# A change to a kernel

A Trainium2 kernel in raw Bass. Each change is traced through the code before it is run; then its result is given, and at the end why.

## The inputs

From the reference program:

~~~python
D_MODEL = 1024
BATCH = 1
SEQ = 1024
DEPTH = 1
DEC_BATCH = 8
DEC_SEQ = 1
PAST_LEN = 8192
PAGE_SIZE = 128
N_META = 16
MIX_WIDTH = D_MODEL
CONV_CH = MIX_WIDTH // 2
CONV_WIDTH = 3
RET_HEADS = 4
QK_DIM = (MIX_WIDTH // 2) // RET_HEADS
V_DIM = (MIX_WIDTH // 2) // RET_HEADS
RET_WIDTH = RET_HEADS * V_DIM
CHUNK = 128
D_FF = 4 * D_MODEL
ROPE_BASE = 10000.0
EPS = 1e-6
IN_WIDTHS = (CONV_CH, CONV_CH, CONV_CH, RET_HEADS * QK_DIM, RET_HEADS * QK_DIM, RET_WIDTH, RET_WIDTH)
IN_TOTAL = sum(IN_WIDTHS)
SPLITS = tuple(int(s) for s in np.cumsum(IN_WIDTHS)[:-1])
kernel_name = "hymba_conv_retention_decode_step"
_drawn_inputs = setup_inputs
def setup_inputs(seed: int = 0) -> dict:
    key = jax.random.key(seed)
    ks = jax.random.split(key, 16)
    f32 = jnp.float32
    return {
        "x_prompt": jax.random.normal(ks[0], (BATCH, SEQ, D_MODEL), f32),
        "x_sample": jax.random.normal(ks[1], (DEC_BATCH, DEC_SEQ, D_MODEL), f32),
        "cache_conv": jax.random.normal(ks[2], (DEPTH, DEC_BATCH, CONV_WIDTH - 1, CONV_CH), f32),
        "state_ret": 0.5 * jax.random.normal(ks[3], (DEPTH, DEC_BATCH, RET_HEADS, QK_DIM, V_DIM), f32),
        "meta_tokens": jax.random.normal(ks[4], (N_META, D_MODEL), f32),
        "norm_mix": 1.0 + 0.02 * jax.random.normal(ks[5], (DEPTH, D_MODEL), f32),
        "w_in": jax.random.normal(ks[6], (DEPTH, D_MODEL, IN_TOTAL), f32) * D_MODEL ** -0.5,
        "conv_w": jax.random.normal(ks[7], (DEPTH, CONV_WIDTH, CONV_CH), f32) * CONV_WIDTH ** -0.5,
        "w_out": jax.random.normal(ks[8], (DEPTH, MIX_WIDTH, D_MODEL), f32) * MIX_WIDTH ** -0.5,
        "norm_mlp": 1.0 + 0.02 * jax.random.normal(ks[9], (DEPTH, D_MODEL), f32),
        "w_up": jax.random.normal(ks[10], (DEPTH, D_MODEL, D_FF), f32) * D_MODEL ** -0.5,
        "w_down": jax.random.normal(ks[11], (DEPTH, D_FF, D_MODEL), f32) * D_FF ** -0.5,
        "norm_final": 1.0 + 0.02 * jax.random.normal(ks[12], (D_MODEL,), f32),
    }
def setup_inputs(seed=0):
    import zlib
    import numpy as np
    out = dict(_drawn_inputs(seed))
    spreads = {}
    factors = {'norm_mlp': 3.573, 'norm_final': 2.859}
    for name, (base, spread) in spreads.items():
        noise = np.random.default_rng([zlib.crc32(name.encode()), seed]).standard_normal(out[name].shape)
        drawn = base * np.exp(spread * noise) if base else spread * noise
        out[name] = __import__('jax').numpy.asarray(drawn.astype(out[name].dtype))
    for name, factor in factors.items():
        out[name] = (out[name] * factor).astype(out[name].dtype)
    return out
~~~

## The kernel

This version passes the check below. Parts that the changes do not touch are left out, as marked.

~~~python
from contextlib import ExitStack
import concourse.bass as bass
import numpy as np
from concourse import mybir
from concourse.alu_op_type import AluOpType as ALU
F32 = mybir.dt.float32
F32R = mybir.dt.float32r
ACT = mybir.ActivationFunctionType
P = 128
D = 1024
META = 16
SEQ = 1024
SAMPLES = 8
PAST = 8192
HEADS = 4
DFF = 4 * D
EPS = 1e-6
DK = 128
KT = D // P
PROMPT = META + SEQ
COLS = PROMPT + SAMPLES
XT = -(-COLS // P)
LAST = COLS - (XT - 1) * P
TAIL = PROMPT - (XT - 1) * P
# ... lines 25 to 28 left out
CH = D // 2
SCALE = float(DK) ** -0.5
U0, C0, B0, Q0, K0, V0, G0 = (4 * i for i in range(7))
GMIX, GMLP, CW, CACHE = 0, KT, 2 * KT, 2 * KT + 12
PROWS = CACHE + SAMPLES * 2 * 4
GAM, GAMP, GAMT, KDEC, KDECT = range(5)
# ... lines 35 to 40 left out
HALF = (COLS - META) // 2
TQ = HALF // 2
SEQ_OUT = [(n, l) for n in range(KT) for l in ((0, 1) if n < 4 else (1, 0))]
GROUPS = len(SEQ_OUT)
A_OP = ((0, 0), 1, (0, 1), 2, 0, (1, 1), 3)
BANK = (0, 1, 0, 1, 2, 1, 2)
STARTS = (True, True, False, False, True, False, False)
UNITS = DFF // P // 2
LASTU = UNITS - 1
BLOCKS = 8
# ... lines 51 to 58 stand in the diff
OF_STEP = (None, 1, 0, 3, 3, 2, 1)
FIRST_AT = (2, 3, 4, 6)
def cols(half):
    c0 = META + HALF * half
    return c0, c0 + HALF
# ... lines 64 to 69 left out
    return wide(t) if n < 2 else wide(t, CONV0) if n < 4 else narrow(t)
def narrow(t):
    return START[t], START[t] + TW
WARM = (7, 12)
AHEAD = {}
# ... lines 75 to 82 stand in the diff
    return P * i, min(P * i + P, COLS)
def program(nc, io):
    ctx = ExitStack()
    with ctx:
        place = [16512]
        def at(name, shape, dt, offset):
            return nc.alloc_sbuf_tensor_at(name, [P, *shape], dt, offset=offset)
# ... lines 90 to 94 left out
        def sem(name):
            return ctx.enter_context(nc.semaphore(name))
# ... lines 97 to 101 left out
        wv_hi = at("wv_hi", [KT, CH], F32R, y)
        wv_lo = at("wv_lo", [KT, CH], F32R, y + KT * CH * 4)
# ... lines 104 to 106 left out
        o = region(XT * CH * 4 + 4 * W4)
        v = at("v", [XT, CH], F32, o)
        k_rot = at("k_rot", [COLS], F32, o + XT * CH * 4)
        q_rot = at("q_rot", [COLS], F32, o + XT * CH * 4 + W4)
        cosr = at("cosr", [COLS], F32, o + XT * CH * 4 + 2 * W4)
        sinr = at("sinr", [COLS], F32, o + XT * CH * 4 + 3 * W4)
        OP = 4 * 4 * HALF
        y_hi = at("y_hi", [KT, 2, HALF], F32R, o)
# ... lines 115 to 122 left out
        x_raw = at("x_raw", [3, D], F32, t)
# ... lines 124 to 140 left out
        S = at("S", [P], F32, region(512))
# ... lines 142 to 148 left out
        small = at("small", [104], F32, region(416))
        eps = small[:, 0:1]
# ... lines 151 to 153 left out
        ssq_f, std_f, rstd_f = small[:, 96:98], small[:, 100:102], small[:, 102:104]
        c_tail = at("c_tail", [HEADS, 2 + SAMPLES], F32, region(160))
        z0 = rstd_at
        O_END = o + 4 * OP
        S_LAST = z0 + 4 * OP
        S_NEXT = S_LAST + 4 * 2 * HALF
        assert S_NEXT + 4 * HALF <= ident_at
        OP_HI = (z0, a + 2 * OP, a, y, z0 + 2 * OP, y + 2 * OP, o)
        OP_LO = (z0 + OP, a + 3 * OP, a + OP, y + OP, z0 + 3 * OP, y + 3 * OP, o + OP)
        b_hi = [at(f"b_hi{i}", [4, HALF], F32R, OP_HI[i]) for i in range(7)]
        b_lo = [at(f"b_lo{i}", [4, HALF], F32R, OP_LO[i]) for i in range(7)]
        h_sq = at("h_sq", [HALF], F32, O_END)
        ssq_h = at("ssq_h", [2, HALF], F32, S_LAST)
        r_all = at("r_all", [2, HALF], F32, S_LAST)
        b_one = at("b_one", [HALF], F32, S_NEXT)
# ... lines 169 to 173 left out
        up_s = [at(f"up_s{i}", [512], F32, p) for i, p in enumerate((S_NEXT, o2 + 12288, O_END, o2 + 12288 + 2176))]
        up_s0 = [up_s[0], at("up_f1", [512], F32, w), at("up_f2", [512], F32, w + 2048), up_s[3]]
        std_row = [at("std_row0", [2, TQ], F32, o2 + 12288), at("std_row1", [2, TQ], F32, O_END)]
        std_col = at("std_col", [12], F32, S_NEXT + 2080)
        h_in = at("h_in", [4, HALF], F32, w)
# ... lines 179 to 181 left out
        a1 = at("a1", [4, HALF], F32, o2)
# ... lines 183 to 185 left out
        m_hi = [[at(f"m_hi{p}_{j}", [2, HALF], F32R, mid_place(p, j, 0)) for j in range(7)] for p in range(2)]
        m_lo = [[at(f"m_lo{p}_{j}", [2, HALF], F32R, mid_place(p, j, 1)) for j in range(7)] for p in range(2)]
        m_raw = [[at(f"m_raw{p}_{j}", [2, HALF], F32, mid_place(p, j, 1)) for j in range(7)] for p in range(2)]
# ... lines 189 to 193 left out
            if n == 1:
                return SECOND[i]
            return FREE[(7 * (n - 2) + i) // 2] + 2048 * ((7 * (n - 2) + i) % 2)
        dn_hi = [[at(f"dn_hi{n}_{i}", [2, P], F32R, dn_place(n, i)) for i in range(7)] for n in range(4)]
        dn_lo = [[at(f"dn_lo{n}_{i}", [2, P], F32R, dn_place(n, i) + 1024) for i in range(7)] for n in range(4)]
# ... lines 199 to 205 stand in the diff
            return prm[:, GMLP + n:GMLP + n + 1]
        def acc(n, which):
            row, half = ACC[n][which]
            return hid[:, row, META + HALF * half:META + HALF * half + HALF]
        h_dram = nc.dram_tensor("h_dram", (P, KT, COLS - META), F32, kind="Internal").ap()
        s_dram = nc.dram_tensor("s_dram", (COLS - META,), F32, kind="Internal").ap()
        r_dram = nc.dram_tensor("r_dram", (COLS - META,), F32, kind="Internal").ap()
        m_dram = nc.dram_tensor("m_dram", (UNITS, P, 7, HALF), F32, kind="Internal").ap()
        pair = [ctx.enter_context(nc.psum_tensor(f"pair{i}", [P, 2, 512], F32)) for i in range(4)]
        bank = [pair[i // 2][:, i % 2, :] for i in range(8)]
        MAIN = bank[0:3]
        O_B, SC_B, KT_B, S_B, SMP_B = bank[3:8]
        XT_B = [(bank[3], bank[4]), (bank[5], bank[6])]
# ... lines 219 to 221 left out
        vs_out, state_in, vbc_in, gain_in = sem("vs_out"), sem("state_in"), sem("vbc_in"), sem("gain_in")
        state_out, S_out, conv_out = sem("state_out"), sem("S_out"), sem("conv_out")
        y_stored = [sem(f"y_stored{i}") for i in range(4)]
# ... lines 225 to 251 left out
        dn_done, dn_read = sem("dn_done"), sem("dn_read")
        mid_in, mid_high, mid_ready = [sem(f"mid_in{j}") for j in range(7)], sem("mid_high"), sem("mid_ready")
        h_back, closed, gathered = [sem(f"h_back{i}") for i in range(4)], sem("closed"), sem("gathered")
        fT_done, fsq_done, fstd_done, frstd_done, f_ready = (sem(n) for n in (
# ... lines 256 to 271 left out
        def half_bank(i):
            return bank[BANK[i]]
        def out_pair(gi):
            return pair[gi % 3 if gi < 12 else 3 if gi == 12 else (gi - 1) % 3]
        def final_bank(i):
            return pair[(3, 2, 3, 2, 3, 2, 1, 0, 3)[i]]
        def final_rows(i):
            l, c0, c1 = FINAL[i]
            return (c1 - c0) * (2 if l is None else 1)
# ... lines 281 to 284 left out
        def _(sp):
# ... lines 286 to 361 left out
            def store_row(q, j):
                which = (0, 6, 2).index(j)
# ... lines 364 to 391 left out
            def load_h(n, i):
                which = (1, 0, 3, 2)[i]
                f, l = n + 4 * (which // 2), which % 2
                if n:
                    sp.wait_ge(dn_read, 7 * (n - 1) + FIRST_AT[i])
                sp.dma_start(h_in[:, i, :], h_dram[:, f, HALF * l:HALF * l + HALF]).then_inc(h_back[i], 16)
# ... lines 398 to 426 left out
            for wi in range(NW):
                b, n = wi // 4, wi % 4
                if wi + 2 < NW:
# ... lines 430 to 436 left out
                        load_mid(7 * (b + 1) + j)
                if wi == 1:
                    store_sums(LASTU)
            sp.wait_ge(dn_done, 7 * (NW - 4))
# ... lines 441 to 456 stand in the diff
            sp.wait_ge(S_out, 16 * HEADS + 16)
        @block.gpsimd
        def _(pool):
            g = nc.gpsimd
            def gain(slot, loaded, gtile, ktiles=KT, k0=0):
                pool.wait_ge(raw_in[slot], loaded)
                wt = unit(slot, ktiles)
                gb = prm[:, gtile + k0:gtile + k0 + ktiles].unsqueeze(2).to_broadcast([P, ktiles, 1024 // ktiles])
                g.tensor_tensor(wt, wt, gb, ALU.mult).then_inc(w_gained, 1)
# ... lines 466 to 470 left out
            g.tensor_tensor(cosr[:, :], cosr[:, :], rstd_b[:, :], ALU.mult)
            g.tensor_tensor(sinr[:, :], sinr[:, :], rstd_b[:, :], ALU.mult).then_inc(rope_ready, 1)
            pool.wait_ge(w_ready, U_IN)
            g.memset(q_smp[:, :, :], 0.0).then_inc(qsmp_set, 1)
            def head(h, last):
                for n in range(INUNITS):
                    if n + 2 < INUNITS:
                        gain((n + 2) % 3, raw_loaded_in(h, n + 2), GMIX)
                    elif not last:
                        gain((n + 2) % 3, raw_loaded_in(h + 1, n + 2 - INUNITS), GMIX)
                    if n < 2:
                        for t in range(NT):
# ... lines 483 to 486 left out
                            g.tensor_tensor(dst[:, a0:a1], rot1[:, s, 0:a1 - a0], rot2[:, s, 0:a1 - a0], ALU.add).then_inc(rot_added, 1)
                    if n == 1:
# ... lines 489 to 491 left out
                        g.tensor_tensor(q_dec[:, 0:full].rearrange("p (c i) -> p c i", i=P),
                                        q_rot[:, 0:full].rearrange("p (c i) -> p c i", i=P),
                                        dec[:, bass.ds(h, 1), :].to_broadcast([P, XT - 1, P]), ALU.mult)
                        g.tensor_tensor(q_dec[:, full:full + TAIL].unsqueeze(1), q_rot[:, full:full + TAIL].unsqueeze(1),
                                        dec[:, bass.ds(h, 1), 0:TAIL], ALU.mult).then_inc(q_ready, 1)
                    if n == 2:
                        for t in range(NT):
                            pool.wait_ge(main_read, G_HEAD * h + (G_IN + NT * n + t + 1))
                            a0, a1 = unit_cols(n, t)
                            g.tensor_tensor(u_n[:, a0:a1], u_n[:, a0:a1], rstd_b[:, a0:a1], ALU.mult).then_inc(u_ready, 1)
                    if n == 4:
                        pool.wait_ge(conv_done, h + 1)
                        yc = y_raw[:, bass.ds(h, 1), META:COLS]
                        g.tensor_tensor(yc, yc, rstd_b[:, META:COLS].unsqueeze(1), ALU.mult).then_inc(gate_ready, 1)
# ... lines 506 to 508 left out
            def residual(n):
                g.tensor_tensor(hid[:, n, META:COLS], x_hi[:, n, META:COLS], x_lo[:, n, META:COLS], ALU.add).then_inc(xs_done, 1)
            def up_sum(u, i):
# ... lines 512 to 524 left out
                if i == 0:
                    g.tensor_tensor(sums[0][:, :], a21, a22, ALU.add).then_inc(up_sums, 1)
# ... lines 527 to 529 left out
                elif i == 2:
# ... lines 531 to 547 left out
            def down_sum(wi):
# ... lines 549 to 556 left out
                g.tensor_tensor(dn_s[0][:, :, :], a21, a22, ALU.add).then_inc(dn_sums, 1)
# ... lines 558 to 562 left out
            def down_low(wi, i):
                n = dn_slot(wi)
                src = dn_raw[wi % 2][:, 2 * A_OP[i][0] + A_OP[i][1], :, :] if i in (0, 2, 5) else dn_s[A_OP[i]][:, :, :]
                pool.wait_ge(dn_high, 7 * wi + i + 1)
                g.tensor_tensor(dn_lo[n][i][:, :, :], src, dn_hi[n][i][:, :, :], ALU.subtract).then_inc(dn_ready, 1)
            for wi in range(NW):
                down_sum(wi)
                for i in range(7):
# ... lines 571 to 577 stand in the diff
                    g.tensor_tensor(c, c, a1[:, n, c0:c1], ALU.add).then_inc(closed, 1)
# ... lines 579 to 594 stand in the diff
            def high(slot, dst_slot, used, dst=w_hi):
                if used is not None:
                    act.wait_ge(main_done, used)
                s.activation(dst[:, dst_slot, :], w_raw[:, slot, :], ACT.Copy).then_inc(w_high, 1)
            act.sem_inc(state_out, 16)
            act.sem_inc(S_out, 16)
            def x_high(i):
                c0, c1 = tok(i)
                for hf in range(2):
                    act.wait_ge(xT_done, 2 * i + hf + 1)
                    src = XT_B[i % 2][hf][:, :].rearrange("p (k c) -> p k c", c=P)[:, :, 0:c1 - c0]
                    s.activation(x_hi[:, 4 * hf:4 * hf + 4, c0:c1], src, ACT.Copy).then_inc(xhi_done, 1)
            for i in range(XT):
                rows = tok(i)[1] - tok(i)[0]
                if i != 1:
                    x_high(i)
                if i == 0:
# ... lines 612 to 614 left out
                    for u in range(U_IN):
                        act.wait_ge(raw_in[u], 16)
                        for k in (2 * u, 2 * u + 1):
                            ins = s.activation(wv_hi[:, k, :], unit(u, 2)[:, k % 2, :], ACT.Copy, scale=prm[:, GMIX + k:GMIX + k + 1])
                        ins.then_inc(w_high, 1)
                    x_high(1)
                act.wait_ge(x_in[i % 3], 16 * (i // 3 + 1) + 16 * (i % 3 == 0) + 16 * (i == XT - 1))
                s.activation(q_dec[0:rows, 0:D], x_raw[0:rows, i % 3, :], ACT.Square, accum_out=ssq_x[0:rows, i:i + 1]).then_inc(ssqx_done, 1)
# ... lines 623 to 625 left out
                s.activation(std_x[0:rows, i:i + 1], ssq_x[0:rows, i:i + 1], ACT.Sqrt, scale=1.0 / D, bias=eps[0:rows, :]).then_inc(stdx_done, 1)
# ... lines 627 to 629 left out
            act.dma_start(io["v_smp"], v[TAIL:LAST, XT - 1, :]).then_inc(vs_out, 16)
            def retention(h, step):
                if step:
                    c = step - 1
                    rows = P if c < XT - 1 else TAIL
                    act.wait_ge(o_done, 9 * h + c + 1)
                    s.activation(o_tok[0:rows, c, :], O_B[0:rows, 0:P], ACT.Copy)
                    s.activation(O_B[0:rows, P:2 * P], O_B[0:rows, 0:P], ACT.Square, accum_out=ms_o[0:rows, c:c + 1]).then_inc(o_read, 1)
                    act.wait_ge(o_read, 9 * h + c + 1)
                if step < XT:
                    c = step
                    rows = P if c < XT - 1 else TAIL
                    kd = KDEC if c < XT - 1 else KDECT
                    wait_alone(act, score_done, 9 * h + c + 1)
                    s.activation(k_tok[0:rows, c % 2, :], KT_B[0:rows, 0:P], ACT.Copy,
                                 scale=hsc[0:rows, bass.ds(h, 1), kd:kd + 1].rearrange("p a b -> p (a b)")).then_inc(ktok_ready, 1)
            def y_high(parts, l):
                c0, c1 = cols(l)
                for k0, k1 in parts:
                    ins = s.activation(y_hi[:, k0:k1, l, :], y_raw[:, k0:k1, c0:c1], ACT.Copy)
                ins.then_inc(yhi_done, 1)
            def head(h, last):
                for n in range(INUNITS):
# ... lines 653 to 657 left out
                    for t in range(NT):
# ... lines 659 to 661 left out
                        if j == 4:
                            act.wait_ge(rot_added, 6 * h + 3)
                            s.activation(k_smp, k_rot[:, PROMPT:COLS], ACT.Copy, scale=SCALE).then_inc(ksmp_ready, 1)
                            s.activation(v_tail[0:TAIL, :].unsqueeze(1), v[0:TAIL, XT - 1:XT, bass.ds(h * P, P)], ACT.Copy).then_inc(vtail_ready, 1)
                        if j == 5:
                            wait_alone(act, state_in, 16 * h + 16)
                            s.activation(state[:, :, :], state[:, :, :], ACT.Copy,
                                         scale=hsc[:, bass.ds(h, 1), GAM:GAM + 1].rearrange("p a b -> p (a b)")).then_inc(state_dec, 1)
# ... lines 670 to 778 left out
            def down_split(wi, i):
# ... lines 780 to 790 left out
                if i in (0, 2, 5):
                    act.wait_ge(dn_in[wi % 2], 64 * (wi // 2 + 1))
                    src = dn_raw[wi % 2][:, 2 * A_OP[i][0] + A_OP[i][1], :, :]
                else:
                    act.wait_ge(dn_sums, 4 * wi + A_OP[i] + 1)
                    src = dn_s[A_OP[i]][:, :, :]
                s.activation(dn_hi[n][i][:, :, :], src, ACT.Copy).then_inc(dn_high, 1)
            def mid_split(m):
                b, j = m // 7, m % 7
                act.wait_ge(mid_in[j], 16 * (b + 1))
                s.activation(m_hi[b % 2][j][:, :, :], m_raw[b % 2][j][:, :, :], ACT.Copy).then_inc(mid_high, 1)
            def squared(q, which):
                act.wait_ge(up_scaled, 4 * q + which + 1)
                x = (hid_half(0, 0), hid_half(6, 0), hid_half(2, 0), hid_half(3, 1))[which]
                s.activation(x, x, ACT.Square).then_inc(mid_set, 1)
# ... lines 806 to 808 left out
            for q in range(UNITS):
                for i in range(7):
                    if i == 0:
# ... lines 812 to 818 left out
                        s.activation(hid_half(0, 1).rearrange("p (t c) -> p t c", c=TQ), pair[0][:, :, 0:TQ], ACT.Copy).then_inc(s1_done, 1)
# ... lines 820 to 824 left out
                    if q == 0 and i == 2:
                        act.wait_ge(up_done, 3)
                        act.wait_ge(op_low[3], 1)
                        s.activation(hid_half(0, 0).rearrange("p (t c) -> p t c", c=TQ), pair[0][:, :, 0:TQ], ACT.Copy).then_inc(x_copied, 1)
# ... lines 829 to 847 left out
            for q, (b, n, ts) in enumerate(DN):
                for i in range(7):
# ... lines 850 to 853 left out
                    elif q < 8:
                        for wi, j in AHEAD.get(7 * q + i, ()):
                            down_split(wi, j)
                    elif q + 2 < NW:
                        down_split(q + 2, i)
                    if q == 0 and i == 3:
                        squared(LASTU, 3)
# ... lines 861 to 873 stand in the diff
            def low(slot, dst_slot, high_count, lo=w_lo, hi=w_hi):
                dve.wait_ge(w_high, high_count)
                d.tensor_tensor(lo[:, dst_slot, :], w_raw[:, slot, :], hi[:, dst_slot, :], ALU.subtract).then_inc(w_ready, 1)
            dve.sem_inc(y_ready, 3)
            d.memset(eps, EPS).then_inc(const_set, 1)
            d.memset(ones[:, :], 1.0).then_inc(const_set, 1)
            def read_v(i):
                rows = tok(i)[1] - tok(i)[0]
                gi = max(2 * i - 1, 0)
                dve.wait_ge(main_done, gi + 1)
                d.tensor_scalar(v[0:rows, i, :], MAIN[gi % 3][0:rows, :], rstd_x[0:rows, i:i + 1], None, ALU.mult).then_inc(main_read, 1)
# ... lines 885 to 889 left out
            def row_rms(i):
                rows = tok(i)[1] - tok(i)[0]
                dve.wait_ge(stdx_done, i + 1)
                d.reciprocal(rstd_x[0:rows, i:i + 1], std_x[0:rows, i:i + 1]).then_inc(rstdx_done, 1)
                dve.wait_ge(rstdx_done, i + 1)
                d.tensor_scalar(diag[0:rows, i % 2, 0:rows], ident[0:rows, 0:rows], rstd_x[0:rows, i:i + 1], None, ALU.mult).then_inc(diag_done, 1)
            dve.wait_ge(ident_in, 16)
            def x_low(i):
                c0, c1 = tok(i)
                for hf in range(2):
                    dve.wait_ge(xhi_done, 2 * i + hf + 1)
                    src = XT_B[i % 2][hf][:, :].rearrange("p (k c) -> p k c", c=P)[:, :, 0:c1 - c0]
                    d.tensor_tensor(x_lo[:, 4 * hf:4 * hf + 4, c0:c1], src, x_hi[:, 4 * hf:4 * hf + 4, c0:c1], ALU.subtract).then_inc(xlo_done, 1)
            for i in range(XT):
                if i != 1:
                    x_low(i)
                if i == 0:
                    for u in range(U_IN):
                        dve.wait_ge(w_high, u + 1)
                        for k in (2 * u, 2 * u + 1):
                            ins = d.scalar_tensor_tensor(out=wv_lo[:, k, :], in0=unit(u, 2)[:, k % 2, :], scalar=prm[:, GMIX + k:GMIX + k + 1],
                                                         in1=wv_hi[:, k, :], op0=ALU.mult, op1=ALU.subtract)
                        ins.then_inc(w_ready, 1)
# ... lines 913 to 928 left out
            def retention(h, step):
                if step:
# ... lines 931 to 936 left out
                    else:
                        dve.wait_ge(S_ready, 9 * h + c)
                        d.scalar_tensor_tensor(out=S[:, :], in0=S[:, :], scalar=hsc[:, bass.ds(h, 1), gp:gp + 1].rearrange("p a b -> p (a b)"),
                                               in1=S_B[:, 0:P], op0=ALU.mult, op1=ALU.add).then_inc(S_ready, 1)
                if step < XT:
                    c = step
                    rows = P if c < XT - 1 else TAIL
                    dve.wait_ge(score_done, 9 * h + c + 1)
                    d.tensor_tensor(s_msk[0:rows, c % 2, 0:rows].unsqueeze(1), SC_B[0:rows, 0:rows].unsqueeze(1), mask[0:rows, bass.ds(h, 1), 0:rows], ALU.mult).then_inc(masked, 1)
            def y_low(parts, l, count):
                c0, c1 = cols(l)
                dve.wait_ge(yhi_done, count)
                for k0, k1 in parts:
                    ins = d.tensor_tensor(y_lo[:, k0:k1, c0:c1], y_raw[:, k0:k1, c0:c1], y_hi[:, k0:k1, l, :], ALU.subtract)
# ... lines 951 to 1130 left out
            def split(x):
                return x.rearrange("p (t c) -> p t c", c=TQ)
# ... lines 1133 to 1163 left out
            for q in range(UNITS):
                yb, zb = pair[1][:, :, 0:TQ], pair[2][:, :, 0:TQ]
                for i in range(7):
# ... lines 1167 to 1169 left out
                    if i == 1:
                        dve.wait_ge(up_done, 7 * q + 2)
                        dve.wait_ge(s1_done, q + 1)
                        d.tensor_tensor(u2, yb, s1, ALU.add).then_inc(up_read, 1)
# ... lines 1174 to 1177 left out
                    if i == 3:
                        dve.wait_ge(up_done, 7 * q + 4)
                        d.tensor_tensor(u3, yb, s1, ALU.add).then_inc(up_read, 1)
                    if i == 4:
# ... lines 1182 to 1187 left out
                        d.tensor_tensor(b22, zb, u3, ALU.add).then_inc(up_read, 1)
                    if i == 5:
# ... lines 1190 to 1192 left out
                        d.tensor_tensor(b21, yb, s1, ALU.add).then_inc(up_read, 1)
                    if i == 6:
                        dve.wait_ge(up_done, 7 * q + 7)
                        d.tensor_tensor(b12, zb, u2, ALU.add).then_inc(up_read, 1)
# ... lines 1197 to 1207 left out
                    elif i >= 2:
                        mid_low(i - 2, 0)
                        mid_low(i - 2, 1)
                    if q == 0 and i == 3:
# ... lines 1212 to 1214 left out
                        d.reciprocal(std_col[0:86, :], std_col[0:86, :]).then_inc(rstd2_done, 1)
# ... lines 1216 to 1218 left out
                        scaled(0, 0)
                        scaled(0, 1)
                    if q == 0 and i == 6:
                        scaled(0, 2)
# ... lines 1223 to 1244 stand in the diff
                            dve.wait_ge(mid_sums, 4 * UNITS)
                        if i == 2:
                            dve.wait_ge(first_saved[LASTU % 2], stores(UNITS, LASTU % 2))
                        if i == 3:
# ... lines 1249 to 1252 left out
                    if i == 0:
                        to = split(a1[:, n, c0:c1])
                    else:
                        to = split(acc(n, OF_STEP[i])[:, c0:c1])
                    if i == 0 and b == 0:
                        d.tensor_copy(to, src).then_inc(dn_read, 1)
                    elif b == 0 and i in (1, 2, 3, 5):
                        k = (1, 2, 3, 5).index(i)
                        dve.wait_ge(h_back[k], 16 * n + 16)
                        d.tensor_tensor(to, src, split(h_in[:, k, :]), ALU.add).then_inc(dn_read, 1)
                    else:
                        if i == 4:
                            dve.wait_ge(dn_read, 7 * q + 4)
                        if q >= NW and i >= 5:
                            dve.wait_ge(closed, 3 * (q - NW + 4) + i - 4)
                        d.tensor_tensor(to, src, to, ALU.add).then_inc(dn_read, 1)
# ... lines 1269 to 1273 left out
                    if q == 1 and i < 4:
                        mid_sum(LASTU, i)
                    if b < BLOCKS - 1:
                        for back in (1, 2):
# ... lines 1278 to 1286 stand in the diff
            def three(out, pairs, waits=None, middle=None):
                for i, (sh, sl, mh, ml) in enumerate(pairs):
                    if waits and i in waits:
                        pe.wait_ge(*waits[i])
                    m_.matmul(out, sh, mh, start=i == 0, stop=False)
                    m_.matmul(out, sh, ml, start=False, stop=False)
                    ins = m_.matmul(out, sl, mh, start=False, stop=i == len(pairs) - 1)
                    if middle and i == len(pairs) // 2 - 1:
                        middle()
                return ins
            def transposes(i):
                c0, c1 = tok(i)
                rows = c1 - c0
# ... lines 1300 to 1302 left out
                for k in range(KT):
                    ins = m_.transpose(XT_B[i % 2][k // 4][:, P * (k % 4):P * (k % 4) + rows], x_raw[0:rows, i % 3, P * k:P * k + P], ident[0:rows, 0:rows])
                    if k % 4 == 3:
                        ins.then_inc(xT_done, 1)
# ... lines 1307 to 1323 left out
            def rms_columns(i):
                c0, c1 = tok(i)
                rows = c1 - c0
# ... lines 1327 to 1329 left out
                m_.matmul(MAIN[gi % 3][:, 0:rows], ones[0:rows, :], diag[0:rows, i % 2, 0:rows], start=True, stop=True).then_inc(main_done, 1)
# ... lines 1331 to 1350 left out
            def retention(h, step):
                if step:
# ... lines 1353 to 1355 left out
                    rows = TAIL if tail else P
# ... lines 1357 to 1378 left out
            def head(h, last):
                for n in range(INUNITS):
                    pe.wait_ge(w_ready, INUNITS * h + (U_IN + n + 1))
                    for t in range(NT):
# ... lines 1383 to 1398 left out
                        if j == 14:
                            pe.wait_ge(o_normed, h + 1)
                            pe.wait_ge(S_ready, 9 * h + 9)
                            for c in range(XT):
                                rows = P if c < XT - 1 else TAIL
                                dst = (SC_B, KT_B, S_B)[c // 4][:, P * (c % 4):P * (c % 4) + rows]
                                ins = m_.transpose(dst, o_tok[0:rows, c, :], ident[0:rows, 0:rows])
# ... lines 1406 to 1413 left out
            for h in range(HEADS):
                ins = m_.transpose(SMP_B[0:2 + SAMPLES, P * h:P * h + P], c_tail[:, h, :], ident[:, :])
            ins.then_inc(ctailT_done, 1)
            def out_group(gi):
# ... lines 1418 to 1430 left out
                for t in range(2):
                    for idx, k in enumerate(K_ORDER):
# ... lines 1433 to 1439 left out
                        ins = m_.matmul(to, sl, mh, start=False, stop=idx == KT - 1)
                ins.then_inc(main_done, 1)
            def row_sums(t):
# ... lines 1443 to 1446 left out
                for l in range(2):
                    ins = m_.matmul(pair[3][:, l, 0:TQ], ones[:, :], ssq_h[:, l, TQ * t:TQ * t + TQ], start=True, stop=True)
                ins.then_inc(sum_done, 1)
            for gi in range(GROUPS):
                out_group(gi)
            def product(to, shs, sls, mhs, mls, i):
                last = len(mhs) - 1
                more = not STARTS[i]
                for k in range(len(mhs)):
                    m_.matmul(to, shs[k], mhs[k], start=STARTS[i] and k == 0, stop=False, skip_group_check=more)
                    m_.matmul(to, shs[k], mls[k], start=False, stop=False, skip_group_check=more)
                    ins = m_.matmul(to, sls[k], mhs[k], start=False, stop=k == last, skip_group_check=more)
                return ins
            for q in range(UNITS):
                for i in range(7):
                    pe.wait_ge(up_ready, 7 * q + i + 1)
                    if i == 0:
                        if q == 0:
                            pe.wait_ge(h_done, GROUPS - 2)
                        elif q == 1:
# ... lines 1467 to 1469 left out
                    elif i == 2:
                        pe.wait_ge(s1_done, q + 1)
                    elif i in (1, 4) and q:
                        pe.wait_ge(up_read, 5 * q - (1 if i == 1 else 0))
                    elif i == 3:
                        pe.wait_ge(up_read, 5 * q + 1)
                    elif i >= 5:
# ... lines 1477 to 1482 left out
                            pe.wait_ge(h_done, GROUPS)
                    for t in range(2):
                        ins = product(pair[BANK[i]][:, t, 0:TQ], [up_hi[i][:, k, :] for k in range(4)], [up_lo[i][:, k, :] for k in range(4)],
                                      [b_hi[i][:, k, TQ * t:TQ * t + TQ] for k in range(4)], [b_lo[i][:, k, TQ * t:TQ * t + TQ] for k in range(4)], i)
# ... lines 1487 to 1496 stand in the diff
                elif i == 8:
# ... lines 1498 to 1504 stand in the diff
            for q, (b, n, ts) in enumerate(DN):
                wi = q if q < NW else q - 3
                for i in range(7):
                    pe.wait_ge(dn_ready, 7 * wi + i + 1)
                    pe.wait_ge(mid_ready, 14 * b + 2 * i + 2)
                    if i == 0:
                        if q:
                            pe.wait_ge(dn_read, 7 * q - 4)
                        else:
                            pe.wait_ge(up_scaled, 4 * LASTU + 1)
                    elif i in (1, 4):
                        if q:
                            pe.wait_ge(dn_read, 7 * q - (1 if i == 1 else 0))
                        else:
                            pe.wait_ge(up_read, 5 * UNITS - (1 if i == 1 else 0))
                    elif i < 4:
                        pe.wait_ge(dn_read, 7 * q + i - 1)
                    else:
# ... lines 1523 to 1534 stand in the diff
    inv = (f(1) / np.power(f(10000), np.arange(0, DK, 2, dtype=f) / f(DK))).astype(f)
    pos = np.concatenate([np.arange(PROMPT, dtype=f), np.full(SAMPLES, PAST, f)])
    ang = (pos[None, :] * inv[:, None]).astype(f)
    cos, sin = np.cos(ang).astype(f), np.sin(ang).astype(f)
# ... lines 1539 to 1543 left out
    for h, g in enumerate(gamma):
# ... lines 1545 to 1561 left out
_OUTS = {
    "y_prompt": (1, SEQ, D),
    "y_sample": (SAMPLES, 1, D),
    "new_conv_prompt": (1, 1, 2, CH),
    "new_ret_prompt": (1, 1, HEADS, DK, DK),
    "new_conv_sample": (1, SAMPLES, 2, CH),
    "new_ret_sample": (1, SAMPLES, HEADS, DK, DK),
}
def kernel(**inputs):
# ... lines 1571 to 1573 left out
    arrays, io = {}, {}
# ... lines 1575 to 1578 left out
    for name, a in arrays.items():
        io[name[:-5]] = nc.dram_tensor(name, a.shape, mybir.dt.from_np(a.dtype), kind="ExternalInput").ap()
    for name, shape in _OUTS.items():
        io[name] = nc.dram_tensor(name + "_dram", shape, F32, kind="ExternalOutput").ap()
    io["v_smp"] = nc.dram_tensor("v_smp_dram", (SAMPLES, CH), F32, kind="Internal").ap()
# ... lines 1584 to 1586 left out
~~~

## The check

Each version is built for the chip and then run in the instruction-level simulator with its race detector on. The run must end, and the outputs must be finite and agree with the reference within bounds. A version can fail by a data race, a semaphore race, a deadlock, NaN or inf, wrong values, a read of memory that it has not written, or a refusal by the build. The simulator fills memory that was never written with NaN and refuses most reads of bytes that still belong to an earlier tile. The race detector takes semaphore waits and drains, with what follows from them, as order. Queue order serves between TensorE's matmuls and transposes, except in the row-tile case below; on another engine it does not order a compute instruction's write after an earlier compute instruction's read, whatever the distance. It also counts as data races, when nothing orders them, two engines on one PSUM bank and 32-partition quadrant, reads included; two matmuls from different row tiles of one tiling mode into one bank and quadrant; and two Pool instructions in which different Q7 cores both read or both write the same 16 partitions, the cores being counted from each operand's start partition. A wait on an engine's compute instruction covers its earlier compute instructions. Most reads of SBUF or PSUM bytes last written under another tensor's name are refused, padding included.

## Change 1, to the kernel above

~~~diff
--- before.py
+++ after.py
@@ -51,8 +51,10 @@
 DN = [(b, n, (0, 1)) for b in range(BLOCKS) for n in range(4 if b < BLOCKS - 1 else 1)] + [(BLOCKS - 1, n, (t,)) for t in range(2) for n in range(1, 4)]
 ND = len(DN)
 NW = 4 * BLOCKS
-FINAL_AT = {(NW, 3): 0, (NW + 1, 0): 1, (NW + 1, 5): 2, (NW + 2, 3): 3}
-NORM_AT = {(NW + 1, 1): 0, (NW + 1, 3): 1, (NW + 2, 1): 2, (NW + 2, 6): 3}
+FINAL_AT = {(NW, 2): 0, (NW, 5): 1, (NW + 1, 2): 2, (NW + 1, 5): 3, (NW + 2, 1): 4}
+NORM_AT = {(NW, 5): (0, 0), (NW, 6): (0, 1), (NW + 1, 2): (1, 0), (NW + 1, 3): (1, 1), (NW + 1, 5): (2, 0), (NW + 1, 6): (2, 1),
+           (NW + 2, 1): (3, 0), (NW + 2, 2): (3, 1), (NW + 2, 4): (4, 0), (NW + 2, 5): (4, 1)}
+EARLY_AT = (NW + 2, 4)
 def dn_slot(wi):
     return wi - NW + 4 if wi >= NW - 2 else 1 if wi > 4 and wi % 2 else 0
 ACC = [[(4, 1), (5, 1), (6, 1), (7, 1)], [(0, 1), (7, 0), (1, 1), (2, 1)], [(0, 0), (3, 1), (1, 0), (2, 0)], [(3, 0), (4, 0), (5, 0), (6, 0)]]
@@ -75,8 +77,15 @@
 for _wi in range(5, 10):
     for _i in range(7):
         AHEAD.setdefault(min(28 + (28 * (_wi - 5) + 4 * _i) // 5 + 1, 55), []).append((_wi, _i))
-FINAL = [(l, c, c + P) for l in range(2) for c in (0, P)] + [(0, 256, 384), (None, 496, HALF), (0, 384, 496), (1, 256, 384), (1, 384, 496)]
-REST = 5
+EDGE = (0, 2 * P + 4, HALF)
+FINAL = [(l, c, c + P) for l in range(2) for c in (0, P)] + [(None, 2 * P, EDGE[1]), (0, EDGE[1], 388), (1, EDGE[1], 388), (1, 388, HALF), (0, 388, HALF)]
+REST, FIRST_LATE, LAST_TILE = 4, 5, 8
+EARLY_F, LATE_F = (0, 1, 2, 4, 5, 6), (3, 7)
+Y_FREE = {4: 1, 5: 1, 6: 1, 7: 1, 8: 3}
+def dn_cols(ts):
+    return (0, HALF) if len(ts) == 2 else (EDGE[ts[0]], EDGE[ts[0] + 1])
+def final_count(i):
+    return i + 1 + (i >= FIRST_LATE)
 def chunk_step(half):
     return half - 15 if 15 <= half <= 15 + XT else None
 def tok(i):
@@ -199,7 +208,8 @@
         gain_f = at("gain_f", [D], F32, FREE[11])
         y_out = [at(f"y_out{s}", [D], F32, FREE[(12, 13, 9, 10)[s]]) for s in range(4)]
         sq_f = at("sq_f", [2, 512], F32, S_LAST)
-        rest_f = at("rest_f", [KT, 2 * (HALF - 496)], F32, O_END)
+        ssq_p, eps_p = small[:, 98:99], small[:, 99:100]
+        rest_f = at("rest_f", [KT, 2 * (EDGE[1] - 2 * P)], F32, O_END)
         def hid_half(n, l):
             return hid[:, n, META + HALF * l:META + HALF * l + HALF]
         def gain_at(n):
@@ -441,16 +451,22 @@
             sp.dma_start(gain_f[:, :], io["norm_final"].unsqueeze(0).to_broadcast([P, D])).then_inc(gain_in, 16)
             for i, (l, c0, c1) in enumerate(FINAL):
                 sp.wait_ge(f_ready, i + 1)
-                y = y_out[i % 4]
-                if l is not None:
+                y, n = y_out[i % 4], c1 - c0
+                if l is None:
+                    for half in range(2):
+                        r0 = HALF * half + c0
+                        sp.dma_start(io["y_prompt"][0, r0:r0 + n, :], y[n * half:n * half + n, :]).then_inc(y_stored[i % 4], 16)
+                elif i == LAST_TILE:
+                    for f in range(2):
+                        sp.wait_ge(f_ready, i + 1 + f)
+                        sp.dma_start(io["y_prompt"][0, c0:c1, CH * f:CH * f + CH], y[:, CH * f:CH * f + CH]).then_inc(y_stored[i % 4], 16)
+                elif l and c1 == HALF:
+                    sp.dma_start(io["y_prompt"][0, HALF + c0:SEQ, :], y[0:n - SAMPLES, :]).then_inc(y_stored[i % 4], 16)
+                    sp.dma_start(io["y_sample"].rearrange("b s d -> (b s) d"), y[n - SAMPLES:n, :]).then_inc(y_stored[i % 4], 16)
+                else:
                     r0 = HALF * l + c0
-                    sp.dma_start(io["y_prompt"][0, r0:r0 + c1 - c0, :], y[0:c1 - c0, :]).then_inc(y_stored[i % 4], 16)
-                else:
-                    n = c1 - c0
-                    sp.dma_start(io["y_prompt"][0, c0:c1, :], y[0:n, :]).then_inc(y_stored[i % 4], 16)
-                    sp.dma_start(io["y_prompt"][0, HALF + c0:SEQ, :], y[n:2 * n - SAMPLES, :]).then_inc(y_stored[i % 4], 16)
-                    sp.dma_start(io["y_sample"].rearrange("b s d -> (b s) d"), y[2 * n - SAMPLES:2 * n, :]).then_inc(y_stored[i % 4], 16)
-            for i, count in enumerate((3, 4, 2, 2)):
+                    sp.dma_start(io["y_prompt"][0, r0:r0 + n, :], y[0:n, :]).then_inc(y_stored[i % 4], 16)
+            for i, count in enumerate((5, 2, 2, 3)):
                 sp.wait_ge(y_stored[i], 16 * count)
             sp.wait_ge(conv_out, 48)
             sp.wait_ge(state_out, 16 * HEADS + 16)
@@ -571,7 +587,7 @@
                     down_low(wi, i)
             def close(q):
                 b, n, ts = DN[q]
-                c0, c1 = TQ * ts[0], TQ * (ts[-1] + 1)
+                c0, c1 = dn_cols(ts)
                 for which, seen in ((2, 1), (1, 2), (3, 5)):
                     pool.wait_ge(dn_read, 7 * q + (seen if q >= NW else 7))
                     c = acc(n, which)[:, c0:c1]
@@ -579,16 +595,13 @@
             def gather(n):
                 for which in range(4):
                     l = which % 2
-                    g.tensor_copy(rest_f[:, n + 4 * (which // 2), 20 * l:20 * l + 20], acc(n, which)[:, 496:HALF]).then_inc(gathered, 1)
+                    g.tensor_copy(rest_f[:, n + 4 * (which // 2), 4 * l:4 * l + 4], acc(n, which)[:, 2 * P:EDGE[1]]).then_inc(gathered, 1)
             for q in range(NW - 4, ND):
                 close(q)
                 if q == NW:
-                    pool.wait_ge(closed, 3)
-                    gather(0)
-                if q >= NW:
-                    pool.wait_ge(dn_read, 7 * q + 7)
-                    pool.wait_ge(closed, 3 * (q - NW + 5))
-                    gather(DN[q][1])
+                    pool.wait_ge(closed, 12)
+                    for n in range(4):
+                        gather(n)
         @block.scalar
         def _(act):
             s = nc.scalar
@@ -861,13 +874,21 @@
                     if q == 0 and i == 0:
                         mid_split(6)
             for i in range(len(FINAL)):
-                rows = final_rows(i)
-                act.wait_ge(fT_done, i + 1)
-                s.activation(sq_f[0:rows, :, :], final_bank(i)[0:rows, :, :], ACT.Square, accum_out=ssq_f[0:rows, i % 2:i % 2 + 1]).then_inc(fsq_done, 1)
-                act.wait_ge(fsq_done, i + 1)
+                rows, count = final_rows(i), final_count(i)
+                fs = 0
+                if i == FIRST_LATE:
+                    fs = 3 * P
+                    act.wait_ge(fT_done, i + 1)
+                    s.activation(sq_f[:, :, 0:fs], final_bank(i)[:, :, 0:fs], ACT.Square, accum_out=ssq_p).then_inc(fsq_done, 1)
+                act.wait_ge(fT_done, count)
+                s.activation(sq_f[0:rows, :, fs:CH], final_bank(i)[0:rows, :, fs:CH], ACT.Square, accum_out=ssq_f[0:rows, i % 2:i % 2 + 1]).then_inc(fsq_done, 1)
+                act.wait_ge(fsq_done, count)
                 if i >= 2:
-                    act.wait_ge(frstd_done, i - 1)
-                s.activation(std_f[0:rows, i % 2:i % 2 + 1], ssq_f[0:rows, i % 2:i % 2 + 1], ACT.Sqrt, scale=1.0 / D, bias=eps[0:rows, :]).then_inc(fstd_done, 1)
+                    act.wait_ge(frstd_done, final_count(i - 2))
+                if i == FIRST_LATE:
+                    act.wait_ge(frstd_done, i + 1)
+                s.activation(std_f[0:rows, i % 2:i % 2 + 1], ssq_f[0:rows, i % 2:i % 2 + 1], ACT.Sqrt, scale=1.0 / D,
+                             bias=(eps_p if i == FIRST_LATE else eps)[0:rows, :]).then_inc(fstd_done, 1)
         @block.vector
         def _(dve):
             d = nc.vector
@@ -1223,22 +1244,35 @@
                         scaled(0, 3)
             def split(x):
                 return x.rearrange("p (t c) -> p t c", c=TQ)
-            def final_norm(i):
-                rows = final_rows(i)
-                dve.wait_ge(fstd_done, i + 1)
-                d.reciprocal(rstd_f[0:rows, i % 2:i % 2 + 1], std_f[0:rows, i % 2:i % 2 + 1]).then_inc(frstd_done, 1)
-                dve.wait_ge(frstd_done, i + 1)
-                if i == 0:
-                    dve.wait_ge(gain_in, 16)
-                if i >= 4:
-                    dve.wait_ge(y_stored[i % 4], 16 * (i // 4))
-                d.scalar_tensor_tensor(out=y_out[i % 4][0:rows, :].rearrange("p (h c) -> p h c", h=2), in0=final_bank(i)[0:rows, :, :],
-                                       scalar=rstd_f[0:rows, i % 2:i % 2 + 1], in1=gain_f[0:rows, :].rearrange("p (h c) -> p h c", h=2),
-                                       op0=ALU.mult, op1=ALU.mult).then_inc(f_ready, 1)
+            def final_norm(i, part=None):
+                rows, j = final_rows(i), i % 2
+                if part != 1:
+                    dve.wait_ge(fstd_done, i + 1)
+                    d.reciprocal(rstd_f[0:rows, j:j + 1], std_f[0:rows, j:j + 1]).then_inc(frstd_done, 1)
+                    dve.wait_ge(frstd_done, final_count(i))
+                    if i == 0:
+                        dve.wait_ge(gain_in, 16)
+                    if i >= 4:
+                        dve.wait_ge(y_stored[i % 4], 16 * Y_FREE[i])
+                if part is None:
+                    d.scalar_tensor_tensor(out=y_out[i % 4][0:rows, :].rearrange("p (h c) -> p h c", h=2), in0=final_bank(i)[0:rows, :, :],
+                                           scalar=rstd_f[0:rows, j:j + 1], in1=gain_f[0:rows, :].rearrange("p (h c) -> p h c", h=2),
+                                           op0=ALU.mult, op1=ALU.mult).then_inc(f_ready, 1)
+                else:
+                    f0, f1 = CH * part, CH * part + CH
+                    ins = d.scalar_tensor_tensor(out=y_out[i % 4][0:rows, f0:f1], in0=final_bank(i)[0:rows, part, :], scalar=rstd_f[0:rows, j:j + 1],
+                                                 in1=gain_f[0:rows, f0:f1], op0=ALU.mult, op1=ALU.mult)
+                    if part or i == LAST_TILE:
+                        ins.then_inc(f_ready, 1)
+            def first_sums():
+                dve.wait_ge(fsq_done, FIRST_LATE + 1)
+                d.tensor_scalar(eps_p, ssq_p, 1.0 / D, EPS, ALU.mult, ALU.add).then_inc(frstd_done, 1)
             for q, (b, n, ts) in enumerate(DN):
-                c0, c1 = TQ * ts[0], TQ * (ts[-1] + 1)
+                c0, c1 = dn_cols(ts)
+                def split(x):
+                    return x.unsqueeze(1) if len(ts) == 1 else x.rearrange("p (t c) -> p t c", c=TQ)
                 for i in range(7):
-                    src = half_bank(i)[:, 0:TQ].unsqueeze(1) if len(ts) == 1 else pair[BANK[i]][:, :, 0:TQ]
+                    src = half_bank(i)[:, 0:c1 - c0].unsqueeze(1) if len(ts) == 1 else pair[BANK[i]][:, :, 0:TQ]
                     dve.wait_ge(dn_done, 7 * q + i + 1)
                     if (b, n) == (0, 2):
                         if i == 1:
@@ -1278,9 +1312,12 @@
                             if i - back in mid_step(n):
                                 mid_low(7 * (b + 1) + mid_step(n)[i - back], back - 1)
                     if (q, i) in NORM_AT:
-                        final_norm(NORM_AT[(q, i)])
-            for i in range(4, len(FINAL)):
+                        final_norm(*NORM_AT[(q, i)])
+            first_sums()
+            for i in range(FIRST_LATE, LAST_TILE):
                 final_norm(i)
+            for part in range(2):
+                final_norm(LAST_TILE, part)
         @block.tensor
         def _(pe):
             m_ = nc.tensor
@@ -1487,10 +1524,14 @@
                     ins.then_inc(up_done, 1)
                     if q == 0 and i < 2:
                         row_sums(i)
-            def final_transposes(i):
+            def final_transposes(i, fs=range(KT), early=False):
                 l, c0, c1 = FINAL[i]
-                pe.wait_ge(closed, 12 if i < 4 else 21)
-                if i == 4:
+                if early:
+                    pe.wait_ge(closed, 18)
+                    pe.wait_ge(dn_read, 7 * (ND - 1))
+                else:
+                    pe.wait_ge(closed, 12 if i < FIRST_LATE else 21)
+                if i == FIRST_LATE and not early:
                     pe.wait_ge(dn_read, 7 * ND)
                 if i in (2, 3, 4, 5):
                     pe.wait_ge(f_ready, i - 1)
@@ -1498,7 +1539,7 @@
                     pe.wait_ge(f_ready, 5)
                 if i == REST:
                     pe.wait_ge(gathered, 16)
-                for f in range(KT):
+                for f in fs:
                     src = rest_f[:, f, :] if l is None else acc(f % 4, 2 * (f // 4) + l)[:, c0:c1]
                     ins = m_.transpose(final_bank(i)[0:final_rows(i), f // 4, P * (f % 4):P * (f % 4) + P], src, ident[:, :])
                 ins.then_inc(fT_done, 1)
@@ -1523,12 +1564,16 @@
                         pe.wait_ge(dn_read, 7 * q + i - 1)
                     wn = dn_slot(wi)
                     for t in ts:
-                        ins = product(half_bank(i)[:, 0:TQ] if len(ts) == 1 else pair[BANK[i]][:, t, 0:TQ], [dn_hi[wn][i][:, k, :] for k in range(2)], [dn_lo[wn][i][:, k, :] for k in range(2)],
-                                      [m_hi[b % 2][i][:, k, TQ * t:TQ * t + TQ] for k in range(2)], [m_lo[b % 2][i][:, k, TQ * t:TQ * t + TQ] for k in range(2)], i)
+                        c0, c1 = dn_cols(ts) if len(ts) == 1 else (TQ * t, TQ * t + TQ)
+                        ins = product(half_bank(i)[:, 0:c1 - c0] if len(ts) == 1 else pair[BANK[i]][:, t, 0:TQ], [dn_hi[wn][i][:, k, :] for k in range(2)], [dn_lo[wn][i][:, k, :] for k in range(2)],
+                                      [m_hi[b % 2][i][:, k, c0:c1] for k in range(2)], [m_lo[b % 2][i][:, k, c0:c1] for k in range(2)], i)
                     ins.then_inc(dn_done, 1)
                     if (q, i) in FINAL_AT:
                         final_transposes(FINAL_AT[(q, i)])
-            for i in range(4, len(FINAL)):
+                    if (q, i) == EARLY_AT:
+                        final_transposes(FIRST_LATE, EARLY_F, True)
+            final_transposes(FIRST_LATE, LATE_F)
+            for i in range(FIRST_LATE + 1, len(FINAL)):
                 final_transposes(i)
 def tables():
     f = np.float32
~~~

### Trace

1. The hunks in order.
- Tables: `FINAL_AT`, `NORM_AT` moved and split; `EARLY_AT` added.
- `EDGE`, `FINAL`, `REST`, `FIRST_LATE`, `Y_FREE`, `dn_cols`, `final_count`: new tile split of columns.
- `small[:, 98:100]` becomes `ssq_p`, `eps_p`; `rest_f` shrinks.
- SP: stores for the rest tile, the last tile in two halves, new totals on `y_stored`.
- Pool: `close` uses `dn_cols`; `gather` copies columns 256:260, all after `close(NW)`.
- ACT: tile 5 squared in two parts, with `fsq_done` and `frstd_done` counts shifted.
- DVE: `final_norm` in parts, `first_sums`, source widths.
- PE: `final_transposes` with `fs` and `early`; product column ranges; tile 5 transposed in two calls.

2. Sizes. HALF = 516, TQ = 258, `EDGE = (0, 260, 516)`. ND = 35, NW = 32. Entries q = 29..31 are t = 0 (260 columns), q = 32..34 are t = 1 (256 columns). The tiles are 0:(0,0,128), 1:(0,128,256), 2:(1,0,128), 3:(1,128,256), 4:(None,256,260), 5:(0,260,388), 6:(1,260,388), 7:(1,388,516), 8:(0,388,516). Each half is covered once. A product of 260 fp32 columns stays inside one 2 KiB bank.

3. Is `closed` at 12 enough for tiles 0 to 3? Each `close` adds 3, so q = 28..31 give 12. For q below NW the pool waits `7 * q + 7`, so the DVE sums of all seven steps are in. Tiles 0 to 3 read columns 0:256, and q >= 32 writes 260:516 only. Closed by `closed` at 12.

4. Does the rest tile read only written bytes? `gather` runs for n = 0..3 and four accumulators, filling `rest_f[:, f, 0:8]` for all eight f: 16 increments, as `pe.wait_ge(gathered, 16)` expects. Its source columns 256:260 belong to t = 0. Tile 4 has 8 rows, stored as `y[0:4]` to row 256 and `y[4:8]` to row 772. Correct.

5. Can a moved wait lock up? PE at (34,1) waits for `gathered` 16 and `f_ready` 3; the gathers follow `close(32)`, and `final_norm(2,1)` sits at DVE (33,6). PE at (34,4) waits `f_ready` 4 from DVE (34,2), whose transposes were issued at (33,5). DVE at (34,4) needs `fstd_done` 5 from the transposes at (34,1). DVE at (33,5) needs `closed` 16, from `close(33)`, which follows the gathers. No cycle appears.

6. Counters of the final stage. `fT_done` rises to 5 for tiles 0..4, 6 for the early part of tile 5, 7 for its late part, 8 for tile 6; `final_count(6) = 8` agrees. `frstd_done`: 5 after tile 4, 6 from `first_sums`, 7 after tile 5; ACT waits 4 and 6 for tile 5, DVE waits 7. `f_ready` is 8 after tile 7, then 9 and 10 for the halves of tile 8, as SP waits.

7. Stores. Slot 0: 1 + 2 + 2 = 5; slot 1: 2; slot 2: 2; slot 3: 1 + 2 = 3. These match `(5, 2, 2, 3)`. `Y_FREE[8] = 3` waits for the full 48 of tiles 0 and 4. Tile 7 stores 120 prompt rows at 904..1023 and 8 sample rows.

8. Values of tile 5. `eps_p = ssq_p / D + EPS`, then `Sqrt(ssq / D + eps_p)`, which is the full mean. `ssq_p` is written by the ACT part square and read after `dve.wait_ge(fsq_done, 6)`. Other uses of `small[:, 98:100]` would lie in left-out lines 151 to 153.

9. Is the early half of tile 5 reading finished accumulators? It takes f in (0,1,2,4,5,6), so n = 0..2, after `closed` 18 and `dn_read` 238. Those cover q up to 33, that is n = 1 and 2 at t = 1, and n = 0 was done at q = 28. The destination `pair[2]` was last read for tile 3, covered by `f_ready` 4. Sound.

10. What happens in `pair[2]` between the two parts? The early call writes `[:, f // 4, 128 * (f % 4)...]` at columns 0:384 of banks 4 and 5, then increments `fT_done` to 6. ACT then runs `act.wait_ge(fT_done, i + 1)` and `s.activation(sq_f[:, :, 0:fs], final_bank(i)[:, :, 0:fs], ACT.Square, accum_out=ssq_p)`, reading banks 4 and 5 on 128 partitions. The late call, `final_transposes(FIRST_LATE, LATE_F)`, writes columns 384:512 of the same two banks, on all four quadrants. The bytes are disjoint; the banks are the same. The Trainium skill's PSUM page says that two engines at once on one bank and quadrant collide even at disjoint columns, so this pair must be ordered.

11. Does anything order the square before the late transposes? The late call waits for:
- `closed` 21: pool, which depends on `dn_read`.
- `dn_read` 245: the last DVE read at q = 34, i = 6.
- `f_ready` 4: `final_norm(3, 1)`.

The whole body of `final_transposes` is printed; there is no wait on `fsq_done`. Could DVE carry it? Before the read at (34,6), DVE runs `final_norm(4, 0)` with `fstd_done` 5 and `final_norm(4, 1)` without a wait. `fstd_done` 5 comes from ACT's Sqrt of tile 4, which stands before the part square of tile 5 in ACT's program; a wait on it covers earlier ACT work, not later. The only DVE wait on that square is `dve.wait_ge(fsq_done, FIRST_LATE + 1)` in `first_sums`, issued after the loop, hence after `dn_read` 245, and its increment goes to `frstd_done`, which PE never waits for.

12. Are the other reuses guarded? Tile 6 goes to `pair[1]` and tile 7 to `pair[0]`, both after `dn_read` 245. Tile 8 goes to `pair[3]` after `f_ready` 5, and `final_norm(4)` follows ACT's square of tile 4 through `fstd_done`. These hold, unlike step 10.

13. Weighing. The counts, store totals, column ranges and arithmetic all close. What remains is ACT's read of banks 4 and 5 against PE's late writes of the same banks and quadrants, with no path of semaphores from the first to the second. It is missing on every schedule, so a detector that works from waits should report it whatever the timing. The forecast is a data race as a PSUM bank conflict on `pair[2]` at tile 5.

Verdict before the run: it fails with a data race (chance of passing: 6 in 100).

### Result

The version failed with a data race.

~~~text
PsumBankConflict: PSUM bank conflict (core 0): PE WRITE(pair2) and the earlier Activation READ(pair2) both use PSUM bank 4, partitions 0-31, and nothing orders them: the earlier instruction is Activation instruction #779 and engine PE is only synchronized with Activation instructions through #778.
Prior Instruction I-4423 : ACT Activation wait:S[fT_done]>=6 out=[dt.float32@sq_f_245_set:[[1024, 128], [512, 2], [1, 384]], dt.float32@small_89_set+98:[[104, 128], [1, 1]]] in=[dt.float32@pair2_set:[[1024, 128], [512, 2], [1, 384]], 0, 1, 0] func=ActivationFunctionType.Square  update:S[fsq_done]++1
Current Instruction I-15717 :  PE Matmult wait:S[f_ready]>=4 out=[dt.float32@pair2_set+384:[[1024, 128], [1, 128]]] in=[dt.float32@ident_86_set:[[128, 128], [1, 128]], dt.float32@hid_55_set+3420:[[8384, 128], [1, 128]]] start_tensor_calc=True stop_tensor_calc=True is_transpose=True tile_size=(128, 128) tile_position=(0, 0) 
~~~

## Trying a fix

Step 11 found this fault. Activation #779 is its part square of tile 5, awaiting `fT_done` 6; the PE write at `pair2+384`, bank 4, is the late transpose of f = 3. PE knows Activation only through #778, so the late call needs its own wait on `fsq_done` 6.

~~~diff
--- before.py
+++ after.py
@@ -1534,4 +1534,5 @@
                 if i == FIRST_LATE and not early:
                     pe.wait_ge(dn_read, 7 * ND)
+                    pe.wait_ge(fsq_done, FIRST_LATE + 1)
                 if i in (2, 3, 4, 5):
                     pe.wait_ge(f_ready, i - 1)
~~~

Tiles 0 to 4 bring `fsq_done` to 5 and the part square brings it to 6, so the wait orders both banks of `pair[2]` before the late writes. The part square needs only `fT_done` 6 from the early call, so no cycle arises. The seventh increment follows `fT_done` 7 and hence the new wait. The remaining risk is a hidden fault in the left-out lines or in the rearranged stores, which seems small. Chance of passing: 92 in 100.

The patched version passed the check.

The pass confirms that ordering the late transposes after the part square clears the race without a lock-up; the patched version was not run on a chip. The patch cures the fault. It gives up the overlap of that square with the late transposes, while the early start and the split square stay. The same wait could stand just before `final_transposes(FIRST_LATE, LATE_F)`.

## Why change 1 failed

The deciding rule is in the check and the Trainium skill's PSUM page: two engines on one bank and quadrant must be ordered, even at disjoint columns. In the passing kernel one `fT_done` increment after all eight transposes kept ACT away until the tile was full. On a chip, an overlap would raise `PSUM_COLLISION` and could give ACT wrong values; not run.

The trace in hindsight. The forecast was right, and steps 10 and 11 decided it. Step 8 left other uses of `small[:, 98:100]` to left-out lines; the patched version keeps `ssq_p` and `eps_p` and passed, which settles that for the check, as it does the lock-up question of step 5. The counts of steps 6 and 7 stand unchanged in it as well. No second fault showed.

To carry over. When a PSUM tile's fill is split so that another engine may read the first part early, check that the writer's second part is ordered after that read, by its own wait or through another engine, wherever the two share a bank and quadrant: disjoint columns do not keep them apart. Follow each indirect wait to see whether it covers that read or only the instruction before it.
